# A change to a kernel

A Trainium2 kernel in raw Bass. Each change is traced through the code before it is run; then its result is given, and at the end why.

## The inputs

From the reference program:

~~~python
D_MODEL = 2048
BATCH = 1
SEQ = 256
DEPTH = 1
EPS = 1e-6
N_BRANCH = 3
BRANCH_WIDTH = D_MODEL // 4
SGU_GROUPS = 8
SGU_GROUP_DIM = BRANCH_WIDTH // SGU_GROUPS
SGU_CHUNK = 128
MOBA_HEADS = 8
MOBA_HEAD_DIM = BRANCH_WIDTH // MOBA_HEADS
MOBA_BLOCK = 256
MOBA_TOPK = 3
MOBA_QBLOCK = 64
POOL_WINDOWS = (2, 4, 8, 16)
POOL_GROUPS = 4
POOL_GROUP_DIM = BRANCH_WIDTH // POOL_GROUPS
IN_SPLIT_POINTS = tuple(BRANCH_WIDTH * i for i in range(1, 7))
IN_WIDTH = 6 * BRANCH_WIDTH + N_BRANCH * D_MODEL
D_FF = 11 * D_MODEL // 4
CONV_WIDTH = 3
N_MOD = 6
_first_inputs = first_inputs
_narrow_inputs = first_inputs
N_META = 16
MLA_HEADS = 16
Q_LORA = 512
KV_LORA = 512
QK_NOPE = 128
QK_ROPE = 64
V_HEAD = 128
ROPE_THETA = 10000.0
Q_BLOCK = 128
SSM_WIDTH = 1024
SSM_GROUP = 16
SSM_GROUPS = SSM_WIDTH // SSM_GROUP
SSM_STATE = 64
DT_MIN = 1e-3
DT_MAX = 1e-1
N_BRANCH_2 = 2
D_FF_2 = -(-8 * D_MODEL // (3 * 256)) * 256
OFF_Q = Q_LORA
OFF_KV = OFF_Q + KV_LORA
def setup_inputs(seed=0):
    out = dict(first_inputs(seed))
    for name, value in second_inputs(seed + 1).items():
        if name != "x":
            out[name + "_2"] = value
    return out
def setup_inputs(seed=0):
    import zlib
    import numpy as np
    out = dict(_drawn_inputs(seed))
    spreads = {}
    factors = {'meta_tokens_2': 8.0,
     'norm_mix_2': 8.0,
     'w_in_2': 4.114,
     'norm_q_2': 8.0,
     'w_q_up_2': 8.0,
     'norm_kv_2': 8.0,
     'w_kv_up_2': 7.282,
     'w_attn_proj_2': 7.275,
     'ssm_lambda_re_2': 64.0,
     'ssm_lambda_im_2': 64.0,
     'ssm_log_step_2': 64.0,
     'ssm_b_re_2': 64.0,
     'ssm_b_im_2': 64.0,
     'ssm_c_re_2': 64.0,
     'ssm_c_im_2': 64.0,
     'ssm_d_2': 5.05,
     'w_glu_val_2': 4.436,
     'w_glu_gate_2': 8.0,
     'w_out_2': 3.797,
     'norm_ffn_2': 64.0,
     'norm_final_2': 7.662}
    for name, (base, spread) in spreads.items():
        noise = np.random.default_rng([zlib.crc32(name.encode()), seed]).standard_normal(out[name].shape)
        drawn = base * np.exp(spread * noise) if base else spread * noise
        out[name] = __import__('jax').numpy.asarray(drawn.astype(out[name].dtype))
    for name, factor in factors.items():
        out[name] = (out[name] * factor).astype(out[name].dtype)
    return out
~~~

## The kernel

This version passes the check below. Parts that the changes do not touch are left out, as marked.

~~~python
from contextlib import ExitStack, contextmanager
import numpy as np
import concourse.bass as bass
from concourse import mybir
F32 = mybir.dt.float32
F32R = mybir.dt.float32r
ALU = mybir.AluOpType
ACT = mybir.ActivationFunctionType
AX = mybir.AxisListType
P = 128
D = 2048
KD = D // P
S = 256
TT = S // P
META = 16
L = S + META
C = 512
# ... lines 18 to 55 left out
G_IN1, G_MERGE, G_OUT1, G_UP, G_DOWN = 72, 12, 16, 88, 48
G_IN2, G_HEADS, G_PROJ, G_GLU, G_OUT2 = 48, 16, 16, 16, 16
N_GROUPS = G_IN1 + G_MERGE + G_OUT1 + G_UP + G_DOWN + G_IN2 + G_HEADS + G_PROJ + G_GLU + G_OUT2 + G_UP + G_DOWN
G_BEFORE_HEADS = G_IN1 + G_MERGE + G_OUT1 + G_UP + G_DOWN + G_IN2
# ... lines 60 to 78 left out
    def add(self, n=1):
        self.k += n
# ... lines 81 to 92 left out
        self.eng, self.sem, self.t = eng, sem, Tally()
# ... lines 94 to 97 left out
def block_program(nc, a, out):
    with ExitStack() as ctx:
# ... lines 100 to 106 left out
        def sem(name):
            if name not in sems:
                sems[name] = ctx.enter_context(nc.semaphore(name))
            return sems[name]
# ... lines 111 to 120 left out
        brow = small("bias_rows", [P, 2, C])
# ... lines 122 to 137 left out
        def u(name, shape, kb, dt=F32):
            return at(name, shape, U + kb, dt)
# ... lines 140 to 144 left out
        macc3 = [u("mod_sum3_0", [P, C], 66), u("mod_sum3_1", [P, C], 110)]
        modr3 = u("mod_rows3", [D // P, P], 75.5)
        X0 = 64 - U
        h1T = [u("h1T_hi", [P, KD, S], 0, F32R), u("h1T_lo", [P, KD, S], 16, F32R)]
        pg = u("proj", [P, BRANCH, TT, C], 32)
        gs1 = [u(f"gates_out{j}", [P, TT, C], 56 + 4 * j) for j in range(2)]
        gb1 = [u(f"gates_in{j}", [P, TT, C], 32 + 4 * j) for j in range(3)]
        h1 = u("h1", [P, TT, D], 56)
        tril = u("tril", [P, P], 88)
        row1, rowT1 = u("row1", [P, 2, D], 32), u("rowT1", [P, D], 48)
        y3T = [u("y3T_hi", [P, 3, 4, S], 64, F32R), u("y3T_lo", [P, 3, 4, S], 76, F32R)]
        wsn = u("sgu_w", [P, 8, P], 56)
        wsT = u("sgu_wT", [P, 8, P], 60)
        yp = u("pool_y", [P, 4, S], 88)
        sgug = u("sgu_g", [P, BW], 92)
        dist = u("alibi_dist", [P, TT, S], 94)
        qkT = u("qkT", [P, 2, 4, P], 100)
        poolm = u("pool_m", [P, 4, TT, S], X0)
        poolw = u("pool_w", [P, 4, P], X0 + 8)
        pooledT = u("pooledT", [P, 4, S], X0 + 10)
        sc1 = u("scores1", [P, 2, S], X0 + 14)
        pT1 = u("probsT1", [P, 2, S], X0 + 10)
        merged = u("merged", [P, TT, D], 0)
        mgT = [u("mgT_hi", [P, KD, S], 88, F32R), u("mgT_lo", [P, KD, S], 104, F32R)]
        mtmp = u("merge_tmp", [P, TT, C], 44)
# ... lines 170 to 177 stand in the diff
        y2 = u("y2", [P, TT, D], 0)
        rowA3, rowB3 = u("rowA3", [P, D], 16), u("rowB3", [P, D], 24)
        n2 = u("n2", [P, TT, D], 0)
        nmeta = u("n_meta", [META, D], 24)
        nT = [u("nT_hi", [P, KD, L], 32, F32R), u("nT_lo", [P, KD, L], 49, F32R)]
        gst = [u(f"gate_stage{j}", [P, TT, C], 66 + 4 * j) for j in range(2)]
        qlat = u("q_lat", [P, TT, LAT], 0)
        kvlat = u("kv_lat", [P, 3, LAT], 4)
        krn = u("k_rope", [P, 3, 2, ROPE], 10)
        krw = u("kr_w", [P, KD, ROPE], 80)
        krwh = u("kr_w_hi", [P, KD, ROPE], 84, F32R)
        krwl = u("kr_w_lo", [P, KD, ROPE], 88, F32R)
        grow2 = u("g_rows2", [P, 2, LAT], 25)
        rope = u("rope_tab", [P, 2, 3, 32], 17)
        ropet = u("rope_tmp", [P, 4, 4, 32], 29)
        qlT = [u("qlT_hi", [P, 4, S], 98, F32R), u("qlT_lo", [P, 4, S], 102, F32R)]
        kvT = [u("kvT_hi", [P, 4, L], 106, F32R), u("kvT_lo", [P, 4, L], 110.25, F32R)]
        krT = u("krT", [P, L], 114.5)
        mask2 = u("mask2", [P, TT, L], 115.5625)
        latsq = u("lat_sq", [P, LAT], 117.75)
        uT = u("uT", [P, KS, CH4, NCH], 84.25)
        bb = u("bb", [P, 2, NST, 16], X0)
        cc = u("cc", [P, 2, NST, 16], X0 + 4)
        Pt = u("phase_p", [P, 2, NST, NA4], X0 + 8)
# ... lines 202 to 227 left out
        qrT = [u("qrT0", [P, S], 51), u("qrT1", [P, S], 68)]
        knT = [u("knT0", [P, 2, L], 52), u("knT1", [P, 2, L], 69)]
        vn2 = [u("v2_0", [P, 3, 2 * NOPE], 54.25), u("v2_1", [P, 3, 2 * NOPE], 71.25)]
        sc2 = u("scores2", [P, 2, L], 57.25)
        pT2 = u("probsT2", [P, 2, 3 * P], 59.5)
        ropeT = [u("rope_cos", [P, S], X0 + 14.75), u("rope_sin", [P, S], 118.25)]
        attT = [u("attT_hi", [P, KD, S], 98, F32R), u("attT_lo", [P, KD, S], X0, F32R)]
        mix2 = u("mix2", [P, TT, D], 48)
        gtmp = u("glu_tmp", [P, 2, TT, C], 24)
        mxT = [u("mxT_hi", [P, KD, S], 66, F32R), u("mxT_lo", [P, KD, S], 82, F32R)]
        fin = u("fin", [P, TT, D], 0)
        rowF = u("rowF", [P, D], 16)
        acc = [ctx.enter_context(nc.psum_tensor(f"acc{i}", [P, 2, C], F32)) for i in range(2)]
        tp = [ctx.enter_context(nc.psum_tensor(f"tp{i}", [P, C], F32)) for i in range(2)]
        ms = [ctx.enter_context(nc.psum_tensor(f"ms{i}", [P, C], F32)) for i in range(2)]
        block = ctx.enter_context(nc.Block())
        raw_in = [sem(f"raw_in{i}") for i in range(4)]
        ada_used, hi_made, lo_made, pe_used = sem("ada_used"), sem("hi_made"), sem("lo_made"), sem("pe_used")
        ada_in = [sem("ada_in0"), sem("ada_in1")]
        mod_used, mod_acc, mod_sum = sem("mod_used"), sem("mod_acc"), sem("mod_sum")
        acc_free = sem("acc_free")
        g1_saved = [sem("g1_saved0"), sem("g1_saved1")]
        tp_full, tp_hi = sem("tp_full"), sem("tp_hi")
        tp_free = [sem("tp_free0"), sem("tp_free1")]
# ... lines 252 to 262 stand in the diff
        def cols(t, n, w=C):
            return t[:, :, n * w:(n + 1) * w]
        def bank(n):
            return acc[n % 2]
        @block.sync
        def _(sp):
            def load(slot, src):
                sp.dma_start(raw[:, slot].rearrange("p k c -> p (k c)"), src).then_inc(raw_in[slot], 16)
            def row(t, g):
                return t[bass.ds(g, 1)].rearrange("g p n -> (g p) n")
            for j in range(4):
                load(j, a["ada_stream"][j])
            with sp.Fori(1, N_FRONT // 4) as i:
                for j in range(4):
                    sp.wait_ge(ada_used, (i - 1) * 4 + j + 1)
                    load(j, row(a["ada_stream"], i * 4 + j))
            for j in range(4):
                sp.wait_ge(ada_used, N_FRONT - 3 + j)
                load(j, a["w_stream"][j])
            def load_ada(dst, slot, src):
                sp.dma_start(dst[slot][:].rearrange("p k c -> p (k c)"), src).then_inc(ada_in[slot], 16)
            for j in range(2):
                load_ada(ada1, j, a["ada_stream"][N_FRONT + j])
            for s in range(G_IN1):
# ... lines 287 to 305 left out
            for s in range(G_OUT1):
# ... lines 307 to 312 left out
            def stream(g0, g1):
                with sp.Fori(0, (g1 - g0) // 4) as i:
                    for j in range(4):
                        sp.wait_ge(pe_used, i * 4 + (g0 + j + 1))
                        load(j, row(a["w_stream"], i * 4 + (g0 + j + 4)))
# ... lines 318 to 321 left out
            g_up = G_IN1 + G_MERGE + G_OUT1
# ... lines 323 to 387 left out
        def _(pool):
# ... lines 389 to 416 left out
            def bias_row(n):
                fetch(f"brow{n % 2}", brow[:, n % 2], bc(a["b_in"][0, n * C:(n + 1) * C]))
# ... lines 419 to 431 left out
            for n in range(2, 4 * 3 + BRANCH):
                pool.wait_ge(acc_free, n - 1)
# ... lines 434 to 437 left out
            def save_mod(count, src, n0, n1):
                pool.wait_ge(sem("mod_rows"), count)
# ... lines 440 to 444 left out
                if i >= 3:
                    pool.wait_ge(sem("g1_used"), i - 2)
                else:
                    pool.wait_ge(sem("pooledT"), 2)
                    pool.wait_ge(tp_full, R1["sgu1"] + 1)
                fetch(f"g1_{br}", gb1[br][:], a["g1_dram"][4 * br + n])
            save_mod(1, modr1, 0, 2)
            for i in range(12):
                gate_back(i)
            pool.wait_ge(sem("mod_saved"), 16)
            pool.wait_ge(sem("y3_lo"), 4)
            fetch("x", x[:], a["x"].rearrange("(t p) d -> p t d", p=P))
            def rsqrt_chunks(so_far):
                q = ssq[:].rearrange("p (t c) -> p t c", c=4)
                pool.wait_ge(sem("ysq"), so_far + 2)
                chain(g.tensor_tensor(rstd[:, 0:2], q[:, :, 0], q[:, :, 1], ALU.add))
                pool.wait_ge(sem("ysq"), so_far + 3)
                chain(g.tensor_tensor(rstd[:, 0:2], rstd[:, 0:2], q[:, :, 2], ALU.add))
                pool.wait_ge(sem("ysq"), so_far + 4)
                chain(g.tensor_tensor(rstd[:, 0:2], rstd[:, 0:2], q[:, :, 3], ALU.add))
                chain(g.tensor_scalar(rstd[:, 0:2], rstd[:, 0:2], 1.0 / D, EPS, ALU.mult, ALU.add))
                chain(g.tensor_tensor(rstd[:, 0:2], rstd[:, 0:2], mhalf[:, 0:2], ALU.pow))
                pool.sem_inc(sem("rstd"), 1)
            pool.wait_ge(sem("mgT"), 1)
# ... lines 469 to 508 stand in the diff
            pool.wait_ge(sem("mod_saved"), 32)
            pool.wait_ge(pe_used, G_IN1 + G_MERGE + G_OUT1 + G_UP)
            fetch("rows4", rowA3[:], bc(mod[5]))
            fetch("rows4", rowB3[:], bc(a["g_post_ffn"]))
            fetch("cols", gmix, a["norm_mix"])
            pool.wait_ge(sem("row4"), 1)
            fetch("rows4", nmeta[:], a["meta"])
            pool.wait_ge(sem("ssq"), norms.n + 1)
            norms.add()
            mr = rstd[:META, 4:5]
            chain(g.tensor_tensor(mr, rsum[:META, 0:1], rsum[:META, 1:2], ALU.add))
            chain(g.tensor_tensor(mr, mr, rsum[:META, 2:3], ALU.add))
            chain(g.tensor_tensor(mr, mr, rsum[:META, 3:4], ALU.add))
# ... lines 522 to 528 stand in the diff
            pool.dma_start(a["x_dram"], x[:]).then_inc(sem("x_saved"), 16)
            pool.wait_ge(sem("in2_lo"), 1)
# ... lines 531 to 536 stand in the diff
            rsqrt_mean(LAT, [(P, 3, 5), (META, 5, 6)])
            fetch("mask2", mask2[:], a["mask2"])
            pool.wait_ge(sem("latT"), 1)
            fetch("ssm_w", braw[:, 0], a["ssm_b_re"])
            fetch("ssm_w", braw[:, 1], a["ssm_b_im"])
            fetch("ssm_w", cc[:, 0], a["ssm_c_re"])
            fetch("ssm_w", cc[:, 1], a["ssm_c_im"])
            fetch("eyek", eyek[:], a["eyek"])
            for r in range(2):
                fetch("ropeT", ropeT[r][:], a["rope_cols"][:, r])
            lr, li, mag, sn, cs = (scol[:, j] for j in (0, 1, 4, 7, 8))
            t5, t6, t9, t10, t11, mag4 = (scol[:, j] for j in (5, 6, 9, 10, 11, 3))
            tt, ts = g.tensor_tensor, g.tensor_scalar
            pool.wait_ge(sem("u_out"), 32)
            g.memset(bsrc[:], 0.0)
            g.memset(ml[0][:], 0.0)
            g.memset(ml[1][:], 0.0)
            g.memset(c5[0][:], 0.0)
            g.memset(c5[1][:], 0.0)
            g.memset(mgt[0][:, :, 0:1], 0.0)
            chain(g.memset(mgt[1][:, :, 0:1], 0.0))
            pool.wait_ge(sem("trig"), 2)
            chain(g.memset(t6, -1.0))
            chain(tt(t9, lr, lr, ALU.mult))
            chain(tt(t10, li, li, ALU.mult))
# ... lines 562 to 600 left out
            def powers(tab, e, count):
# ... lines 602 to 604 left out
                while n < count:
# ... lines 606 to 669 left out
            fetch("cols", gcol, a["norm_ffn"])
# ... lines 671 to 682 left out
        def _(act):
# ... lines 684 to 686 left out
            def split():
                s = m.slot
                up = 0 if m.i is None else m.i * (m.per // 4)
                act.wait_ge(raw_in[s % 4], (up + (N_FRONT + s) // 4 + 1) * 16)
                sc.activation(whi[:, s % 4], raw[:, s % 4], ACT.Copy).then_inc(hi_made, 1)
                m.add()
# ... lines 693 to 699 left out
            def squares(src, junk, where, cs, more=False):
                for k, c in enumerate(cs):
                    ins = sc.activation(junk(k), src(k), ACT.Square, accum_out=ssq[:where, c:c + 1])
# ... lines 703 to 712 left out
            def to(s):
                while m.n <= s:
                    split()
                    if m.n >= 4 * BRANCH + 6 and m.n % 4 == 2 and m.n < 4 * (BRANCH + 12) + 6:
                        gate((m.n - 6) // 4 - BRANCH)
            def gate(n):
                act.wait_ge(acc_free, BRANCH + n + 1)
                v = gs1[n % 2][:].rearrange("p t c -> p (t c)")
                sc.activation(v, v, ACT.Sigmoid).then_inc(sem("g1_act"), 1)
            def gelu(n):
                act.wait_ge(acc_free, n + 1)
# ... lines 724 to 757 left out
            def exps(sct, w):
                act.wait_ge(sem("max"), units.n + 1)
                s, f = units.slot % 2, units.slot % 4
                sc.activation(sct[:, s, 0:w], sct[:, s, 0:w], ACT.Exp, bias=nmax[:, f:f + 1],
                              accum_out=rsum[:, f:f + 1]).then_inc(sem("exp"), 1)
# ... lines 763 to 780 left out
                act.wait_ge(sem("pv1"), 4 * (hp + 1))
                sc.activation(y3T[0][:, 1, hp], ms[1][:, 0:S], ACT.Copy).then_inc(sem("y3_hi"), 1)
            to(70)
            r = R1["mod_rows1"]
            act.wait_ge(tp_full, r + 1)
            chain(sc.activation(modr1[0:2 * D // P], tp[r % 2][0:2 * D // P, 0:P], ACT.Copy))
            act.sem_inc(tp_free[r % 2], 1)
            act.sem_inc(sem("mod_rows"), 1)
            to(73)
            rounds.add(R_MERGE - rounds.n)
            for n in range(4):
                to(G_IN1 + 3 * n + 6)
                for k in range(2 * n, 2 * n + 2):
                    turn_hi(mgT[0][:, 2 * k:2 * k + 2].rearrange("p a b -> p (a b)"))
            def chunk_squares(y, n, ready):
                act.wait_ge(acc_free, ready)
                for t in range(TT):
                    ins = sc.activation(sqj[:], cols(y, n)[:, t], ACT.Square, accum_out=ssq[:, t * 4 + n:t * 4 + n + 1])
                    chain(ins)
                act.sem_inc(sem("ysq"), 1)
            def square(src, dst):
                chain(sc.activation(sqj[:], src, ACT.Square, accum_out=dst))
            def bank_squares(n, ready):
                act.wait_ge(pe_used, ready)
# ... lines 805 to 817 stand in the diff
                for t in range(TT):
                    ins = sc.activation(cols(y, n)[:, t], cols(x, n)[:, t], ACT.Copy, scale=rstd[:, 2 + t:3 + t])
                ins.then_inc(sem("x_normed"), 1)
            def hi_mod(n):
                for k in range(2 * n, 2 * n + 2):
                    act.wait_ge(tp_full, rounds.n + 1)
                    for q in range(2):
                        kk = 2 * k + q
                        ins = sc.activation(h2T[0][:, kk], tp[rounds.slot % 2][:, q * S:(q + 1) * S], ACT.Identity,
                                            scale=scol2[:, 0, kk:kk + 1], bias=mcol[:, KD + kk:KD + kk + 1])
                    ins.then_inc(tp_hi, 1)
                    rounds.add()
            def hi_gain(dst, col, n, off=0):
                for k in range(2 * n, 2 * n + 2):
                    act.wait_ge(tp_full, rounds.n + 1)
                    for q in range(2):
                        kk = 2 * k + q
                        ins = sc.activation(dst[:, kk, off:off + S], tp[rounds.slot % 2][:, q * S:(q + 1) * S], ACT.Copy,
                                            scale=col[:, kk:kk + 1])
                    ins.then_inc(tp_hi, 1)
                    rounds.add()
            act.wait_ge(sem("ld_x"), 32)
            g0 = G_IN1 + G_MERGE
# ... lines 841 to 856 stand in the diff
            hi_mod(0)
            normed(y1, 2, 3, R_OUT1 + 1)
            hi_mod(1)
            split()
            normed(y1, 3, 4, R_OUT1 + 1)
            hi_mod(2)
            hi_mod(3)
            rounds.add(1)
            upc = Tally()
            act.wait_ge(sem("ld_wconv"), 16)
            def up1(c, last=False):
                act.wait_ge(pe_used, upc.n * 4 + (G_IN1 + G_MERGE + G_OUT1 + 4))
                if not upc.early(1):
                    act.wait_ge(sem("hid_lo"), upc.n)
                for f in range(4):
                    ins = sc.activation(zc[:, f], bank(upc.slot)[:].rearrange("p a (b s) -> p (a b) s", s=S)[:, f],
                                        ACT.Identity, scale=wconv[:, bass.ds(c, 1), f, 2:3].rearrange("p a b -> p (a b)"),
                                        bias=wconv[:, bass.ds(c, 1), f, 3:4].rearrange("p a b -> p (a b)"))
                ins.then_inc(sem("z_mid"), 1)
                if not last:
                    split()
                act.wait_ge(sem("z_conv"), upc.n + 1)
                sc.activation(zc[:, 0:2], zc[:, 0:2], ACT.Gelu_apprx_tanh).then_inc(sem("z_gelu"), 1)
                if not last:
                    split()
                act.wait_ge(sem("z_mul"), upc.n + 1)
                sc.activation(hid[0][:, bass.ds(c * 2, 2), :], zc[:, 0:2], ACT.Copy).then_inc(sem("hid_hi"), 1)
                if not last:
                    split()
                    split()
                upc.add()
            for _ in range(2):
                split()
            up1(0)
            up1(1)
            with engine_loop(act, FC // 2 - 2, (m, 8), (upc, 2)) as i:
                for j in range(2):
                    up1(i * 2 + 2 + j)
            up1(FC - 2)
            act.wait_ge(sem("mod_saved"), 32)
            up1(FC - 1, True)
# ... lines 898 to 905 stand in the diff
                        down_squares(n - 1)
                    if n == 1 and q == 4:
                        act.wait_ge(sem("ld_rows4"), 48)
                        for c in range(4):
# ... lines 910 to 924 stand in the diff
            normed(y2, 1, 6, R_DOWN1 + 1)
            hi_gain(nT[0], gmix, 0, META)
            normed(y2, 2, 7, R_DOWN1 + 1)
            hi_gain(nT[0], gmix, 1, META)
            split()
            normed(y2, 3, 8, R_DOWN1 + 1)
            hi_gain(nT[0], gmix, 2, META)
            hi_gain(nT[0], gmix, 3, META)
            split()
            act.wait_ge(sem("ld_krw"), 32)
            sc.activation(krwh[:], krw[:], ACT.Copy).then_inc(sem("in2_hi"), 1)
            for _ in range(5):
                split()
            rounds.add(1)
            act.wait_ge(sem("lat"), 1)
            squares(lambda k: qlat[:, k], lambda k: latsq[:], P, (0, 1)).then_inc(sem("ssq"), 1)
            act.wait_ge(sem("lat"), 2)
            act.wait_ge(sem("ssq"), SSQ_LAT)
            squares(lambda k: kvlat[:, k], lambda k: latsq[:], P, (3, 4), True)
            squares(lambda k: kvlat[:META, 2], lambda k: latsq[:META, :], META, (5,)).then_inc(sem("ssq"), 1)
            for _ in range(8):
                split()
            rounds.add(1)
            for k in range(2):
# ... lines 949 to 954 left out
            def gates(n):
# ... lines 956 to 962 left out
                act.sem_inc(acc_free, 1)
# ... lines 964 to 1098 left out
        def _(dve):
            chain = Chain(dve, sem("dve_chain"))
            m, chunks, rounds, los, norms = Tally(), Tally(), Tally(), Tally(), Tally()
            v = nc.vector
            def split():
                s = m.slot
                dve.wait_ge(hi_made, m.n + 1)
                v.tensor_tensor(wlo[:, s % 4], raw[:, s % 4], whi[:, s % 4].bitcast(F32), ALU.subtract).then_inc(lo_made, 1)
                m.add()
            def finish(n=4):
# ... lines 1109 to 1111 left out
                b = bank(chunks.slot)
                chunks.add()
# ... lines 1114 to 1171 left out
            def evac(c):
# ... lines 1173 to 1178 left out
                v.tensor_tensor(o, bank(c)[:], brow[:, c % 2:c % 2 + 1, :].to_broadcast([P, TT, C]), ALU.add).then_inc(acc_free, 1)
            def to(s):
                while m.n <= s:
                    r = m.n // 2 - 1
                    if m.n % 2 == 0 and r < A_IN:
                        ada_group(ada1, macc1[r // 4 % 2], r % 4)
                    split()
                    if m.n % 4 == 2 and m.n < 4 * (BRANCH + 12) + 6:
                        evac((m.n - 6) // 4)
# ... lines 1188 to 1245 left out
            def softmax_in(sct, w, a_, scale, b_):
                s, f = units.slot % 2, units.slot % 4
                chain(v.scalar_tensor_tensor(sct[:, s, 0:w], a_, scale, b_, ALU.mult, ALU.add))
# ... lines 1249 to 1289 left out
                    turn_lo(*(d[:, 2 * k:2 * k + 2].rearrange("p a b -> p (a b)") for d in (mgT[1], mgT[0])))
            for i in range(G_MERGE):
                n, br = divmod(i, 3)
                to(G_IN1 + i + 2)
                if i == 1:
                    mod_cols(8)
                dve.wait_ge(pe_used, G_IN1 + i + 1)
                dve.wait_ge(sem(f"ld_g1_{br}"), 16 * (n + 1))
                o, b = cols(merged, n), bank(BRANCH + 12 + i)
                if br == 0:
                    chain(v.tensor_tensor(o, b[:], gb1[br][:], ALU.mult))
                    dve.sem_inc(acc_free, 1)
                    dve.sem_inc(sem("g1_used"), 1)
                else:
                    chain(v.tensor_tensor(mtmp[:], b[:], gb1[br][:], ALU.mult))
                    dve.sem_inc(acc_free, 1)
                    dve.sem_inc(sem("g1_used"), 1)
                    chain(v.tensor_tensor(o, o, mtmp[:], ALU.add))
                if br == 2:
                    dve.sem_inc(sem("merged"), 1)
                if i in (4, 7, 10):
                    merged_lo(i // 3 - 1)
            chunks.add(CH_OUT1)
            def gained(y, n, row):
# ... lines 1314 to 1328 stand in the diff
                ins.then_inc(sem("x_new"), 1)
            def lo_mod(n):
                for k in range(2 * n, 2 * n + 2):
                    dve.wait_ge(tp_hi, los.n + 1)
                    for q in range(2):
                        kk = 2 * k + q
                        ins = v.tensor_scalar(modt2[:, q], tp[rounds.slot % 2][:, q * S:(q + 1) * S], scol2[:, 0, kk:kk + 1],
                                              mcol[:, KD + kk:KD + kk + 1], ALU.mult, ALU.add)
                    chain(ins)
                    chain(v.tensor_tensor(h2T[1][:, 2 * k:2 * k + 2], modt2[:], h2T[0][:, 2 * k:2 * k + 2].bitcast(F32), ALU.subtract))
                    dve.sem_inc(tp_free[rounds.slot % 2], 1)
                    los.add()
                    rounds.add()
            def lo_gain(lo, hi, col, n, off=0):
                for k in range(2 * n, 2 * n + 2):
                    dve.wait_ge(tp_hi, los.n + 1)
                    for q in range(2):
                        kk = 2 * k + q
                        ins = v.scalar_tensor_tensor(lo[:, kk, off:off + S], tp[rounds.slot % 2][:, q * S:(q + 1) * S],
                                                     col[:, kk:kk + 1], hi[:, kk, off:off + S].bitcast(F32), ALU.mult, ALU.subtract)
                    ins.then_inc(tp_free[rounds.slot % 2], 1)
                    los.add()
                    rounds.add()
            to(G_IN1 + G_MERGE + 1)
            for n in range(4):
                for g in range(4):
                    split()
                    if n == 0 and g == 1:
                        merged_lo(3)
                        turned()
                        dve.sem_inc(sem("mgT"), 1)
                    if n < 3:
                        ada_group(ada2, macc2[n], g)
                    if n == 0 and g == 3:
                        dve.wait_ge(sem("ld_rows2"), 32)
                        dve.wait_ge(sem("ld_x"), 32)
                        chain(v.tensor_tensor(rowA2[:], rowA2[:], rowB2[:], ALU.mult))
                    if n == 3 and g == 1:
                        mod_bias(36, 48, 3)
                        dve.wait_ge(sem("mod_cols"), 2)
                        dve.wait_ge(sem("ld_cols"), 16)
# ... lines 1370 to 1386 stand in the diff
            def up1(c, last=False):
                b = bank(chunks.slot)[:].rearrange("p a (b s) -> p (a b) s", s=S)
                chunks.add()
                dve.wait_ge(sem("z_mid"), upc.n + 1)
                for tap in (1, 0):
                    sh = 2 - tap
                    for f in range(4):
                        wv = wconv[:, bass.ds(c, 1), f, tap:tap + 1].rearrange("p a b -> p (a b)")
                        ins = v.scalar_tensor_tensor(zc[:, f, sh:S], b[:, f, 0:S - sh], wv, zc[:, f, sh:S],
                                                     ALU.mult, ALU.add)
                    chain(ins)
                dve.sem_inc(acc_free, 1)
                dve.sem_inc(sem("z_conv"), 1)
                if not last:
                    split()
                dve.wait_ge(sem("z_gelu"), upc.n + 1)
                chain(v.tensor_tensor(zc[:, 0:2], zc[:, 0:2], zc[:, 2:4], ALU.mult))
                dve.sem_inc(sem("z_mul"), 1)
                if not last:
                    split()
                dve.wait_ge(sem("hid_hi"), upc.n + 1)
                hi, lo = (d[:, bass.ds(c * 2, 2), :] for d in hid)
                v.tensor_tensor(lo, zc[:, 0:2], hi.bitcast(F32), ALU.subtract).then_inc(sem("hid_lo"), 1)
                if not last:
# ... lines 1411 to 1426 left out
            chain(v.tensor_copy(modr3[:], tp[rounds.slot % 2][0:D // P, 0:P]))
            dve.sem_inc(tp_free[rounds.slot % 2], 1)
            dve.sem_inc(sem("mod_rows"), 1)
            rounds.add()
            up1(FC - 2)
            up1(FC - 1, True)
            dve.wait_ge(sem("ld_rows4"), 32)
            chain(v.tensor_tensor(rowA3[:], rowA3[:], rowB3[:], ALU.mult))
            dve.sem_inc(sem("row4"), 1)
            g0 = G_IN1 + G_MERGE + G_OUT1 + G_UP
            for n in range(4):
                for q in range(12):
                    split()
                    if n == 1 and q == 8:
                        dve.wait_ge(sem("rstd"), R_META)
                        norms.add()
                        chain(v.tensor_scalar(nmeta[:], nmeta[:], rstd[:META, 4:5], None, ALU.mult))
                        dve.sem_inc(sem("row4"), 1)
                    if n == 2 and q == 4:
                        dve.wait_ge(sem("ld_cols"), 32)
                        dve.wait_ge(tp_full, rounds.n + 1)
                        chain(v.tensor_tensor(metaT, tp[rounds.slot % 2][:, 0:KD * META].rearrange("p (k s) -> p k s", s=META),
                                              gmix.unsqueeze(2).to_broadcast([P, KD, META]), ALU.mult))
                        dve.sem_inc(tp_free[rounds.slot % 2], 1)
# ... lines 1451 to 1469 stand in the diff
            v.tensor_tensor(krwl[:], krw[:], krwh[:].bitcast(F32), ALU.subtract).then_inc(sem("in2_lo"), 1)
            b = finish(2)
            chain(v.tensor_copy(qlat[:], b[:]))
            dve.sem_inc(acc_free, 1)
            dve.sem_inc(sem("lat"), 1)
            def rotate(dst, src, cos, sin, tmp):
                x1, x2 = half_of(src, 0), half_of(src, 1)
                chain(v.tensor_tensor(tmp[0], x1, cos, ALU.mult))
                chain(v.tensor_tensor(tmp[1], x2, sin, ALU.mult))
                chain(v.tensor_tensor(tmp[2], x2, cos, ALU.mult))
                chain(v.tensor_tensor(tmp[3], x1, sin, ALU.mult))
                chain(v.tensor_tensor(half_of(dst, 0), tmp[0], tmp[1], ALU.subtract))
                chain(v.tensor_tensor(half_of(dst, 1), tmp[2], tmp[3], ALU.add))
            def half_of(t, k):
                h = ROPE // 2
                return t[:, :, k * h:(k + 1) * h] if len(t.shape) == 3 else t[:, :, :, k * h:(k + 1) * h]
            split()
            dve.wait_ge(sem("ld_krw"), 32)
            dve.wait_ge(sem("kr"), 1)
            v.tensor_copy(krT[0:ROPE, :], ms[1][0:ROPE, 0:L]).then_inc(sem("kr_copied"), 1)
            split()
            dve.wait_ge(tp_full, rounds.n + 1)
            for np_, t0, t1 in ((P, 0, 2), (META, 2, 3)):
                src = tp[rounds.slot % 2][:np_, t0 * ROPE:t1 * ROPE].rearrange("p (t d) -> p t d", d=ROPE)
# ... lines 1494 to 1501 left out
            dve.sem_inc(acc_free, 1)
# ... lines 1503 to 1512 left out
            for n in range(2):
# ... lines 1514 to 1517 left out
                dve.sem_inc(acc_free, 1)
# ... lines 1519 to 1567 left out
            for n in range(8):
                for _ in range(4):
                    split()
                chunks.add()
# ... lines 1572 to 1671 left out
            for n in range(4):
# ... lines 1673 to 1680 left out
                chain(tt(cols(mix2, n), b[:], gbuf[n % 2][:], ALU.mult))
                dve.sem_inc(acc_free, 1)
# ... lines 1683 to 1688 left out
            for n in range(4):
                finish(2)
                dve.wait_ge(sem("glu_sig"), n + 1)
                dve.sem_inc(acc_free, 1)
# ... lines 1693 to 1697 left out
                dve.sem_inc(acc_free, 1)
# ... lines 1699 to 1701 left out
                chain(tt(cols(mix2, n), cols(mix2, n), gtmp[:, j], ALU.add))
# ... lines 1703 to 1707 left out
            for n in range(4):
                b = finish(3)
                tt(cols(x, n), b[:], cols(x, n), ALU.add).then_inc(acc_free, 1)
# ... lines 1711 to 1714 left out
            def gated(c, first=False):
# ... lines 1716 to 1724 left out
                r2 = rrow.unsqueeze(1).to_broadcast([P, 2, S])
                tt(zc[:, 2:4], b[:, 0].rearrange("p (f s) -> p f s", s=S), r2, ALU.mult).then_inc(sem("z_rms"), 1)
                dve.wait_ge(sem("z_silu"), up2.n + 1)
                chain(tt(zc[:, 0:2], zc[:, 0:2], r2, ALU.mult))
                chain(tt(zc[:, 0:2], b[:, 1].rearrange("p (f s) -> p f s", s=S), zc[:, 0:2], ALU.mult))
                dve.sem_inc(acc_free, 1)
# ... lines 1731 to 1737 left out
            with engine_loop(dve, FC // 2 - 1, (m, 8), (chunks, 2), (up2, 2), (chain.t, 4)) as i:
                for j in range(2):
                    gated(i * 2 + 2 + j)
            for n in range(4):
                if n < 3:
                    b = finish(12)
                else:
# ... lines 1745 to 1747 left out
                    b = bank(chunks.slot)
                    chunks.add()
                tt(cols(x, n), b[:], cols(x, n), ALU.add).then_inc(acc_free, 1)
                if n == 0:
                    dve.wait_ge(sem("ld_rowF"), 16)
                dve.wait_ge(acc_free, chunks.n)
                chain(tt(cols(fin, n), cols(x, n), rowF[:, n * C:(n + 1) * C].unsqueeze(1).to_broadcast([P, TT, C]), ALU.mult))
# ... lines 1755 to 1758 left out
        def _(pe):
            m, chunks, rounds = Tally(), Tally(), Tally()
            mm, tr = nc.tensor.matmul, nc.tensor.transpose
            def begin_chunk():
                if not chunks.early(2):
                    pe.wait_ge(acc_free, chunks.n - 1)
                b = bank(chunks.slot)
                chunks.add()
# ... lines 1767 to 1848 left out
            sums = Tally()
# ... lines 1850 to 1857 left out
            def to(s):
                while m.n <= s:
                    g = m.n % 4
                    if g == 0:
                        begin_chunk()
                    rows_group(bank(chunks.slot - 1), h1T, g)
# ... lines 1864 to 1870 left out
            def product(j):
                t = ring(f"mod{j}")
                pe.wait_ge(mod_acc, sums.n + 1)
# ... lines 1874 to 1877 left out
                sums.add()
            def mod_product(macc, col):
                pe.wait_ge(mod_acc, sums.n + 1)
# ... lines 1881 to 1883 left out
                sums.add()
# ... lines 1885 to 1924 left out
            pe.wait_ge(acc_free, Z_ + 1)
# ... lines 1926 to 1934 left out
            def qk_turn(hp):
                pe.wait_ge(acc_free, K_ + 1)
# ... lines 1937 to 1953 left out
            def pv1(hp, n):
                h, qt = divmod(n, 2)
                copied(R1[f"p{4 * hp + n}"])
                if n == 0:
                    if hp:
                        pe.wait_ge(sem("y3_lo"), hp)
                    else:
                        pe.wait_ge(sem("yp_hi"), 2)
                        pe.wait_ge(acc_free, VA_ + 1)
# ... lines 1963 to 2033 left out
            def quarters(y, count):
                r = []
                def ahead(g):
                    for n in ((0, 1), (2,), (3,), ())[g]:
                        pe.wait_ge(sem("x_normed"), count + n + 1)
# ... lines 2039 to 2042 left out
            def down(hid_count):
                pe.wait_ge(sem("hid_lo"), hid_count - 1)
                with engine_loop(pe, 2, (m, 24), (chunks, 2)) as i:
                    for _ in range(2):
                        rows_chunk(hid, TT, DOWN_TILES, hidden=hid_count)
            def up_pairs(n):
                with engine_loop(pe, n, (m, 8), (chunks, 2)) as i:
                    for _ in range(2):
                        cols_chunk(h2T)
            cols_chunk(h2T, quarters(y1, 0))
# ... lines 2053 to 2066 left out
            rows_chunk(nT, TT, [4] * 4, META, ahead=quarters(y2, 4))
# ... lines 2068 to 2088 left out
            pe.wait_ge(acc_free, chunks.n - 1)
# ... lines 2090 to 2097 left out
            with engine_loop(pe, 4, (m, 8), (chunks, 2)) as i:
# ... lines 2099 to 2181 left out
            def pv(j, h, r0, r1):
                copied(r0)
                copied(r1)
# ... lines 2185 to 2211 left out
            pe.wait_ge(acc_free, chunks.n)
# ... lines 2213 to 2224 left out
            for j in range(KS):
# ... lines 2226 to 2228 left out
                if j:
                    pe.wait_ge(sem("y_cp"), j)
                    pv(j - 1, 1, r2, r3)
# ... lines 2232 to 2244 left out
                r1 = p_turn(j, 1)
# ... lines 2246 to 2252 left out
                pv(j, 0, r0, r1)
# ... lines 2254 to 2256 left out
                r2 = p_turn(j, 2)
# ... lines 2258 to 2264 left out
            pv(KS - 1, 1, r2, r3)
            proj(3)
            chunks.add()
            pe.wait_ge(sem("head_free"), 2 * KS)
            for n in range(1, 4):
                if n > 1:
                    pe.wait_ge(acc_free, chunks.n - 1)
                chunks.add()
                for g in range(4):
                    rows_group(bank(n + 1), attT, g)
            pe.wait_ge(acc_free, chunks.n)
# ... lines 2276 to 2283 left out
            for n in range(4):
                b = begin_chunk()
                for g in range(4):
# ... lines 2287 to 2293 left out
                    if g == 1 and n:
                        pe.wait_ge(acc_free, CH_OUT2 + n)
                        x_r.append(quarter(x, n - 1))
            def first_up(g):
                if g == 2:
                    pe.wait_ge(acc_free, CH_OUT2 + 4)
# ... lines 2300 to 2311 left out
def kernel(**inputs):
# ... lines 2313 to 2328 left out
    def pairs(a_, b_, w=256):
        k = a_.shape[0]
        return np.stack([a_.reshape(k, -1, w), b_.reshape(k, -1, w)], 2).reshape(k, -1)
# ... lines 2332 to 2426 left out
~~~

## The check

Each version is built for the chip and then run in the instruction-level simulator with its race detector on. The run must end, and the outputs must be finite and agree with the reference within bounds. A version can fail by a data race, a semaphore race, a deadlock, NaN or inf, wrong values, a read of memory that it has not written, or a refusal by the build. The simulator fills memory that was never written with NaN and refuses most reads of bytes that still belong to an earlier tile.

## Change 1, to the kernel above

~~~diff
--- before.py
+++ after.py
@@ -170,8 +170,7 @@
         y1 = u("y1", [P, TT, D], 56)
         rowA2, rowB2 = u("rowA2", [P, D], 0), u("rowB2", [P, D], 8)
         scol2 = u("scale_cols2", [P, 2, KD], 72)
-        sums1 = u("sums1", [P, 3, TT, 4], 72.25)
-        work1 = u("root_tmp1", [P, 2, 2 * TT], 72.5)
+        sums1 = u("sums1", [P, TT, 4], 72.25)
         modt2 = u("mod_tmp2", [P, 2, S], 74)
         h2T = [u("h2T_hi", [P, KD, S], -B64, F32R), u("h2T_lo", [P, KD, S], 16 - B64, F32R)]
         hid = [u("hid_hi", [P, KF, S], 32, F32R), u("hid_lo", [P, KF, S], 76, F32R)]
@@ -252,11 +251,9 @@
         vt = brow[:].rearrange("p a b -> p (a b)")[:, 0:8 * NCH].rearrange("p (r q c) -> p r q c", r=2, q=4)
         sqj = brow[:, 0]
         gcol, gmix = mcol[:, 0:KD], mcol[:, KD:2 * KD]
-        prodj = brow[:, 1]
         wflat = wconv[:].rearrange("p a b c -> p (a b c)")
         metaT = wflat[:, 0:KD * META].rearrange("p (k s) -> p k s", s=META)
-        sums2 = wflat[:, 256:280].rearrange("p (i t c) -> p i t c", i=3, c=4)
-        work2 = wflat[:, 280:288].rearrange("p (i t) -> p i t", i=2)
+        sums2 = wflat[:, 256:264].rearrange("p (t c) -> p t c", c=4)
         rrow = wconv[:].rearrange("p a b c -> p (a b c)")[:, 0:S]
         modr1 = wconv[0:2 * D // P].rearrange("p a b c -> p (a b c)")[:, 0:P]
         zc = brow[:].rearrange("p a b -> p (a b)").rearrange("p (f s) -> p f s", f=4)
@@ -469,40 +466,28 @@
             fetch("rows2", rowA2[:], bc(mod[2]))
             fetch("rows2", rowB2[:], bc(a["g_post_mix"]))
             fetch("cols", scol2[:, 1], a["g_pre_ffn"])
-            def roots(so_far, sums, w, n):
+            def roots(so_far, sums, n):
                 q = ssq[:].rearrange("p (t c) -> p t c", c=4)
                 r1, r2 = rstd[:, 0:2], rstd[:, 2:4]
-                add, mul = (lambda o, a_, b_: chain(g.tensor_tensor(o, a_, b_, ALU.add))), (lambda o, a_, b_: chain(g.tensor_tensor(o, a_, b_, ALU.mult)))
+                add = lambda o, a_, b_: chain(g.tensor_tensor(o, a_, b_, ALU.add))
                 def root(o, src):
                     chain(g.tensor_scalar(o, src, 1.0 / D, EPS, ALU.mult, ALU.add))
                     chain(g.tensor_tensor(o, o, mhalf[:, 0:2], ALU.pow))
                     pool.sem_inc(sem("rstd"), 1)
-                xx_, xy, aa = w[:, 0, 0:2], w[:, 0, 2:4], w[:, 1, 0:2]
                 pool.wait_ge(sem("ysq"), so_far + 2)
                 add(r1, q[:, :, 0], q[:, :, 1])
-                pool.wait_ge(sem("ysq"), so_far + 3)
-                add(r1, r1, q[:, :, 2])
-                pool.wait_ge(sem("sums"), 3 * n)
-                pool.wait_ge(sem("gained"), 8 * n - 2)
-                for i, o in ((0, xy), (1, aa), (2, xx_)):
-                    add(o, sums[:, i, :, 0], sums[:, i, :, 1])
-                    add(o, o, sums[:, i, :, 2])
-                add(xx_, xx_, sums[:, 2, :, 3])
-                pool.wait_ge(sem("ysq"), so_far + 4)
-                add(r1, r1, q[:, :, 3])
+                for c in (2, 3):
+                    pool.wait_ge(sem("ysq"), so_far + c + 1)
+                    add(r1, r1, q[:, :, c])
                 root(r1, r1)
-                pool.wait_ge(sem("gained"), 8 * n)
-                add(xy, xy, sums[:, 0, :, 3])
-                add(xy, xy, xy)
-                pool.wait_ge(sem("sums"), 3 * n + 1)
-                add(aa, aa, sums[:, 1, :, 3])
-                mul(aa, aa, r1)
-                add(aa, aa, xy)
-                mul(aa, aa, r1)
-                add(aa, aa, xx_)
-                root(r2, aa)
+                pool.wait_ge(sem("sums"), 4 * n - 2)
+                add(r2, sums[:, :, 0], sums[:, :, 1])
+                for c in (2, 3):
+                    pool.wait_ge(sem("sums"), 4 * n - 3 + c)
+                    add(r2, r2, sums[:, :, c])
+                root(r2, r2)
             pool.wait_ge(pe_used, G_IN1 + G_MERGE + 4)
-            roots(0, sums1, work1, 1)
+            roots(0, sums1, 1)
             pool.wait_ge(sem("mod_rows"), 1)
             fetch("wconv", wconv[:], a["conv"])
             save_mod(2, modr3[:], 3, 4)
@@ -522,7 +507,7 @@
             chain(g.tensor_scalar(mr, mr, 1.0 / D, EPS, ALU.mult, ALU.add))
             chain(g.tensor_tensor(mr, mr, mhalf[:META, 0:1], ALU.pow))
             pool.sem_inc(sem("rstd"), 1)
-            roots(4, sums2, work2, 2)
+            roots(4, sums2, 2)
             fetch("krw", krw[:], a["w_kr"])
             fetch("krw", rope[:], a["rope"])
             pool.wait_ge(sem("x_new"), 8)
@@ -531,6 +516,7 @@
             fetch("kr", grow2[:, 0], bc(a["norm_q"]))
             fetch("kr", grow2[:, 1], bc(a["norm_kv"]))
             pool.wait_ge(sem("x_saved"), 16)
+            pool.wait_ge(sem("x_normed"), 8)
             for j, name in enumerate(("lam_re", "lam_im", "log_step")):
                 fetch("ssm", scol[:, j], a[name])
             rsqrt_mean(LAT, [(P, 0, 2)])
@@ -805,13 +791,11 @@
                 for t in range(TT):
                     square(bank(n)[:, t], ssq[:, t * 4 + n:t * 4 + n + 1])
                 act.sem_inc(sem("ysq"), 1)
-            def gain_squares(y, sums, n, ready):
-                act.wait_ge(sem("gained"), 2 * ready - 1)
+            def x_squares(sums, n, new):
+                act.wait_ge(sem("x_new"), new)
                 for t in range(TT):
-                    square(cols(y, n)[:, t], sums[:, 1, t, n:n + 1])
-            def x_squares(sums, n):
-                for t in range(TT):
-                    square(cols(x, n)[:, t], sums[:, 2, t, n:n + 1])
+                    square(cols(x, n)[:, t], sums[:, t, n:n + 1])
+                act.sem_inc(sem("sums"), 1)
             def normed(y, n, new, root):
                 act.wait_ge(sem("x_new"), new)
                 act.wait_ge(sem("rstd"), root)
@@ -841,16 +825,10 @@
             for n in range(3):
                 to(g0 + 4 * n + 5)
                 bank_squares(n, g0 + 4 * n + 4)
-                x_squares(sums1, n)
-                if n == 2:
-                    x_squares(sums1, 3)
-                gain_squares(y1, sums1, n, n + 1)
-            act.sem_inc(sem("sums"), 3)
-            to(g0 + G_OUT1 + 1)
+            to(g0 + G_OUT1 + 2)
             bank_squares(3, g0 + G_OUT1)
-            gain_squares(y1, sums1, 3, 4)
-            act.sem_inc(sem("sums"), 1)
-            split()
+            for n in range(4):
+                x_squares(sums1, n, n + 1)
             act.wait_ge(sem("mod_cols"), 3)
             normed(y1, 0, 1, R_OUT1 + 1)
             normed(y1, 1, 2, R_OUT1 + 1)
@@ -898,8 +876,6 @@
             g0 = G_IN1 + G_MERGE + G_OUT1 + G_UP
             def down_squares(n):
                 bank_squares(n, g0 + 12 * (n + 1))
-                x_squares(sums2, n)
-                gain_squares(y2, sums2, n, 5 + n)
             for n in range(4):
                 for q in range(12):
                     if n and q == 2:
@@ -910,15 +886,12 @@
                             ins = sc.activation(sqj[:META], nmeta[:, c * C:(c + 1) * C], ACT.Square, accum_out=rsum[:META, c:c + 1])
                             chain(ins)
                         act.sem_inc(sem("ssq"), 1)
-                    if n == 3 and q == 4:
-                        x_squares(sums2, 3)
-                        act.sem_inc(sem("sums"), 2)
                     split()
             bank_squares(3, g0 + G_DOWN)
-            gain_squares(y2, sums2, 3, 8)
-            act.sem_inc(sem("sums"), 1)
             rounds.add(1)
             split()
+            for n in range(4):
+                x_squares(sums2, n, 5 + n)
             sc.activation(nT[0][:, :, 0:META], metaT, ACT.Copy).then_inc(sem("in2_hi"), 1)
             act.wait_ge(sem("ld_cols"), 32)
             normed(y2, 0, 5, R_DOWN1 + 1)
@@ -1314,15 +1287,8 @@
                 b = bank(chunks.slot)
                 chunks.add()
                 v.tensor_tensor(cols(y, n), b[:], row[:, n * C:(n + 1) * C].unsqueeze(1).to_broadcast([P, TT, C]),
-                                ALU.mult).then_inc(sem("gained"), 1)
+                                ALU.mult).then_inc(acc_free, 1)
                 return n
-            def products(y, sums, n, count):
-                dve.wait_ge(sem("gained"), 2 * count - 1)
-                dve.sem_inc(acc_free, 1)
-                for t in range(TT):
-                    chain(v.scalar_tensor_tensor(prodj, cols(y, n)[:, t], 1.0, cols(x, n)[:, t], ALU.mult, ALU.mult,
-                                                 accum_out=sums[:, 0, t, n:n + 1]))
-                dve.sem_inc(sem("gained"), 1)
             def x_new(y, n):
                 for t in range(TT):
                     ins = v.scalar_tensor_tensor(cols(x, n)[:, t], cols(y, n)[:, t], rstd[:, t:t + 1], cols(x, n)[:, t], ALU.mult, ALU.add)
@@ -1370,17 +1336,15 @@
                         v.scalar_tensor_tensor(scol2[:, 0], mcol[:, 2 * KD:3 * KD], 1.0, scol2[:, 1], ALU.add, ALU.mult).then_inc(sem("mod_cols"), 1)
                 dve.wait_ge(sem("ysq"), n + 1)
                 gained(y1, n, rowA2)
-                products(y1, sums1, n, n + 1)
+            dve.wait_ge(acc_free, chunks.n)
             rstd_wait()
             norms.add()
-            x_new(y1, 0)
-            x_new(y1, 1)
+            for n in range(4):
+                x_new(y1, n)
             split()
             lo_mod(0)
-            x_new(y1, 2)
             lo_mod(1)
             split()
-            x_new(y1, 3)
             lo_mod(2)
             lo_mod(3)
             upc = Tally()
@@ -1451,19 +1415,17 @@
                         rounds.add()
                 dve.wait_ge(sem("ysq"), 5 + n)
                 gained(y2, n, rowA3)
-                products(y2, sums2, n, 5 + n)
+            dve.wait_ge(acc_free, chunks.n)
             rstd_wait()
             norms.add()
-            x_new(y2, 0)
-            x_new(y2, 1)
+            for n in range(4):
+                x_new(y2, n)
             split()
             dve.wait_ge(sem("in2_hi"), 1)
             v.tensor_tensor(nT[1][:, :, 0:META], metaT, nT[0][:, :, 0:META].bitcast(F32), ALU.subtract).then_inc(sem("in2_lo"), 1)
             lo_gain(nT[1], nT[0], gmix, 0, META)
-            x_new(y2, 2)
             lo_gain(nT[1], nT[0], gmix, 1, META)
             split()
-            x_new(y2, 3)
             lo_gain(nT[1], nT[0], gmix, 2, META)
             lo_gain(nT[1], nT[0], gmix, 3, META)
             dve.wait_ge(sem("in2_hi"), 2)
~~~

### Trace

1. Hunks in order.
- h1: `sums1` shrinks to `[P, TT, 4]` at 72.25; `work1` goes.
- h2: `prodj` and `work2` go; `sums2` becomes `wflat[:, 256:264]`.
- h3: Pool `roots` sums x² directly: waits on `ysq` and `sums`, writes `rstd[:, 0:4]`.
- h4: second call is `roots(4, sums2, 2)`.
- h5: Pool gains `wait_ge(sem("x_normed"), 8)` before the `scol` fetches.
- h6: ACT `gain_squares` goes; `x_squares` waits `x_new`, increments `sums`.
- h7: ACT first phase: `to(g0 + G_OUT1 + 2)`, bank 3, four `x_squares`.
- h8, h9: ACT second phase likewise.
- h10: DVE `gained` increments `acc_free` directly; `products` and semaphore `gained` go.
- h11, h12: DVE waits `acc_free, chunks.n`, then makes all four `x_new` before the splits.

2. Counts of `sums`. ACT gives one per `x_squares`: 1 to 4 in phase one, 5 to 8 in phase two. Pool with n=1 waits `4*n-2` = 2, then 3 and 4. With n=2 it waits 6, 7, 8. Column c is complete at count 4(n-1)+c+1, which matches: c=1 at 2, c=3 at 4. Each square passes through `chain(...)` before `act.sem_inc`, so the count follows completion. Only ACT increments `sums` in the printed lines.

3. Counts of `rstd`. `roots` still increments twice, r1 then r2. DVE's `rstd_wait` therefore needs only r1, and ACT's `normed(..., R_OUT1 + 1)` needs r2. The body of `rstd_wait` is left out, but its call and the order of increments are unchanged.

4. Is there a cycle, since r2 now depends on `x_new`? Phase one: ACT `bank_squares(3)` gives `ysq` 4; Pool makes r1; DVE runs `x_new` 0..3, giving counts 1..4; ACT squares and gives `sums` 1..4; Pool makes r2; ACT runs `normed`. DVE's `x_new(n)` needs nothing from ACT after `ysq` 4. No cycle. Phase two is the same chain with `ysq` 8, `x_new` 5..8 and `sums` 5..8.

5. Does the extra early ACT split block? `to(s)` leaves m.n = s+1. Before, `to(g0+17)` gave g0+18 and a later `split()` gave g0+19. Now `to(g0+18)` gives g0+19 before `bank_squares(3, g0+16)`. Split number g0+18 needs its raw slot loaded; by the printed `stream` pattern a load of group s waits `pe_used` ≥ s-3, here g0+15. The loader lines of this phase are left out. PE's group g0+14 needs DVE's low part g0+14: DVE starts the 16 splits at g0+2, so this one is n=3, g=0, after `ysq` 3 only. ACT gives `ysq` 3 in its n=2 trip, which precedes this `to`. DVE reaches g0+18 without `ysq` 4. PE's fourth chunk needs two banks' turnover, meaning the second output chunk freed after `ysq` 2. No cycle.

6. DVE after the loop: `x_new` ×4, `split()` of g0+18 (its `hi_made` is already given), `lo_mod(0)`, `lo_mod(1)`, `split()` of g0+19. ACT: normed 0, 1, `hi_mod(0)`, normed 2, `hi_mod(1)`, `split()` g0+19. DVE's second split waits for this ACT split, whose predecessors need DVE only through `tp_free`, given by `lo_mod(0)` and `lo_mod(1)` ahead of it. Phase two: DVE splits, then waits `in2_hi` 1; ACT gives it after its squares, which need only `x_new` 8, already issued. Order holds.

7. Does `dve.wait_ge(acc_free, chunks.n)` have the right total? G_IN1 = 72 groups is 18 chunks, so BRANCH is 6; merge uses `bank(BRANCH + 12 + i)`, twelve more, each with one `sem_inc(acc_free, 1)`. Output chunks follow from CH_OUT1, whose definition is left out; 18+12 = 30 is the expected base, and four `gained` make both sides 34. `up1` adds one chunk and one increment for each of FC = 22. Phase two then has four more, 60 on both sides. An excess of chunks.n would hang, but each `add` has one increment here, and the last loop of the kernel waits `acc_free, chunks.n` in the same form.

8. Same-engine hazard: the Trainium skill's Vector page warns that DRAIN does not make a read after a write safe. `gained` writes y and `x_new` reads it. The increment sits on the `gained` instruction itself and the wait for the full total stands before `x_new`, so all four y chunks have landed. The row operand is chained before the first `gained`.

9. PSUM. ACT reads bank n in `bank_squares`, chained, then `ysq`; DVE waits `ysq, n+1` (or 5+n) before reading it; PE writes again only after `acc_free`, now fired by completion of that read. No two engines share the bank at once.

10. x and y on two engines. ACT squares x column n after `x_new` n+1 while DVE writes columns n+1 onward; these are disjoint. ACT's `normed` overwrites y column n after `x_new` n+1, so DVE's read of y is over. Pool saves x after `x_new` 8 and ACT only reads it then.

11. First reads and reuse of `sums1`. It occupies 32 bytes at U+72.25, inside `y3T_hi` (64 to 76) and `hid_hi`. PE's reads of y3T end with merge, before output chunks reach ACT. `hid_hi` is written by ACT's `up1` after `normed` has waited for r2, hence after Pool's reads. Every column 0..3 and both t are written before Pool reads them.

12. `sums2` is `wflat` 256..263; `metaT` ends at 255, and wconv has 22·16 = 352 elements. The last DVE reads of wconv precede `hid_lo`, PE's down groups and `pe_used`, which ACT awaited. Next writer of the area after Pool's reads: none printed before `rstd` R_DOWN1+1.

13. `sqj` is `brow[:, 0]`; `zc` covers the same bytes. In phase one ACT writes both in its own order with `chain`; in phase two the last `zc` read by DVE precedes `hid_lo` and so the down groups. `prodj` has no printed reader left.

14. Partial sums in r2. `add(r2, ...)` of phase two overwrites `rstd[:, 2:4]`, which ACT's phase-one `normed` read; Pool has by then waited `sums` 6, later in ACT's stream and behind chained squares. r1 of phase two follows `ysq` 6, which follows all phase-one `x_new` reads. Shapes are `[P, 2]` in every operand, all in SBUF, legal for GpSimd.

15. Waits removed with `gained`: Pool's `gained` 8 also guarded `fetch("krw", rope[:])`, which lands at 17 inside rowA3 (16 to 24). The new `sums` 8 implies `x_new` 8, which follows DVE's `acc_free` wait and all `gained` reads. `krw` at 80 overlies `hid_lo`; `ysq` 8 implies PE finished down. Both closed.

16. Added wait `x_normed` 8: ACT increments four times per phase, total 8. ACT's path to the eighth (`normed(y2, 3)`) needs `tp_full`, `tp_free`, splits and r2, none from a later Pool instruction; `ld_krw` is waited for only afterwards and is fetched earlier. It also orders ACT's reads of x before the `scol` fetches.

17. Values: r2 = (mean of new x² + EPS)^-0.5, the direct form of what the expansion x² + 2r·xy + r²·y² gave, with less cancellation.

18. Weighing: no fault found. The riskiest new access is `x_new` reading y just written by the same engine, closed by `dve.wait_ge(acc_free, chunks.n)`. The residue is the left-out CH_OUT1 and any unseen waiter on `gained`. The forecast is a pass.

Verdict before the run: it passes the check (chance of passing: 90 in 100).

### Result

The version passed the check. It also gave the right result on a Trainium2 chip.

## Why change 1 passed

A near version failed with a data race:

~~~text
RaceCondition: Single-core race (core 0)
READ(y1_111) without proper synchronization with prior op WRITE(y1_111) which is DVE instruction #494, but this READ is only synchronized with DVE instructions through #490.
Prior Instruction I-4954 : DVE TensorTensor wait:S[ysq]>=4 out=[dt.float32@y1_111_set+1536:[[4096, 128], [2048, 2], [1, 512]]] in=[dt.float32@acc1_set:[[1024, 128], [1, 1024]], dt.float32@rowA2_112_set+1536:[[2048, 128], [0, 2], [1, 512]]] op=AluOpType.mult  update:S[acc_free]++1
[cut]
~~~

From that version to this one:

~~~diff
--- before.py
+++ after.py
@@ -517,4 +517,5 @@
             fetch("kr", grow2[:, 1], bc(a["norm_kv"]))
             pool.wait_ge(sem("x_saved"), 16)
+            pool.wait_ge(sem("x_normed"), 8)
             for j, name in enumerate(("lam_re", "lam_im", "log_step")):
                 fetch("ssm", scol[:, j], a[name])
@@ -888,4 +889,5 @@
                     split()
             bank_squares(3, g0 + G_DOWN)
+            rounds.add(1)
             split()
             for n in range(4):
@@ -1335,4 +1337,5 @@
                 dve.wait_ge(sem("ysq"), n + 1)
                 gained(y1, n, rowA2)
+            dve.wait_ge(acc_free, chunks.n)
             rstd_wait()
             norms.add()
@@ -1413,4 +1416,5 @@
                 dve.wait_ge(sem("ysq"), 5 + n)
                 gained(y2, n, rowA3)
+            dve.wait_ge(acc_free, chunks.n)
             rstd_wait()
             norms.add()
~~~

The place most easily broken is y1, written by `gained(y1, 3, rowA2)` and read soon after by `x_new(y1, 3)` on the same engine. The old kernel was protected in `products`: `dve.wait_ge(sem("gained"), 2 * count - 1)` waited for each gain before y was read. The change removes that block. `rstd_wait()` cannot replace it, since r1 follows ACT's `ysq`, and ACT squares the PSUM bank without waiting for the gain.

The replacement is `dve.wait_ge(acc_free, chunks.n)`. The increment sits on the gain itself (`ALU.mult).then_inc(acc_free, 1)`), so the full total means column 3 has landed.

The near version lacked this wait in both phases. Its message names the writer, #494, `wait:S[ysq]>=4`, at offset 1536 = 3 × 512, `update:S[acc_free]++1`: the gain of column 3. The read was synchronized only through #490. The printed part of the message does not name the reader's engine or instruction; by the printed code it is DVE's `x_new(y1, 3)`, the only printed read of that column before ACT's `normed` overwrites it. The y2 twin was never reported: not run.

The rule is in the message and in the Trainium skill's Vector engine page: DRAIN does not make a same-engine read after a write safe.

The trace in hindsight. Step 8 decided it: the increment is on the gain, and the wait for the total stands before `x_new`. Three side claims are false. Step 6, "need DVE only through `tp_free`": `normed` also waits `x_new`, and ACT waits `mod_cols` 3; all were issued earlier on DVE, so no cycle. Step 5's "DVE reaches g0+18 without `ysq` 4" holds only for the count `m.n`: DVE's split number g0+18 stands after the last gain, hence after `ysq` 4, but ACT's `bank_squares(3, g0 + G_OUT1)` needs PE only through group g0+15, so there is still no cycle. Step 15, "Pool's `gained` 8": the second `roots` call had n = 2, so it waited `8 * n` = 16. Steps 3, 5 and 7 leaned on left-out lines (`rstd_wait`, loader, `CH_OUT1`), and steps 12 and 16 on the unprinted shape of `wconv` and place of `scol`. The pass settles the doubt in step 7 about `CH_OUT1` and that about unseen waiters on `gained`: no hang.

To carry over. When a change removes a block that waited on a producer's semaphore between two VectorE instructions, check that another wait that covers that producer's completion, or an explicit drain, stands before the read; a wait routed through engines that waited neither for the producer nor for a later VectorE instruction does not cover it.
